# A change to a kernel

A Trainium2 kernel in raw Bass. Each change is traced through the code before it is run; then its result is given, and at the end why.

## The inputs

From the reference program:

~~~python
D_MODEL = 1024
BATCH = 1
SEQ = 256
DEPTH = 2
D_MIX = D_MODEL
D_FF = 2816
NORM_EPS = 1e-6
CONV_W = 4
A_WIDTH = 384
A_HEADS = 6
A_HEAD_DIM = A_WIDTH // A_HEADS
LRU_C = 8.0
B_WIDTH = 384
B_HEADS = 6
B_HEAD_DIM = B_WIDTH // B_HEADS
B_GROUPS = 2
B_STATE = 128
B_CHUNK = 128
B_CONV_DIM = B_WIDTH + 2 * B_GROUPS * B_STATE
B_IN = B_WIDTH + B_CONV_DIM + B_HEADS
C_WIDTH = 256
C_GROUPS = 4
C_GROUP_DIM = C_WIDTH // C_GROUPS
C_CHUNK = 128
IN_COLS = 2 * A_WIDTH + B_IN + 2 * C_WIDTH
DEPTH_2 = 1
SSM_WIDTH = D_MODEL // 2
SSM_GROUP = 16
SSM_GROUPS = SSM_WIDTH // SSM_GROUP
SSM_STATE = 64
DT_MIN = 1e-3
DT_MAX = 1e-1
CONV_CH = D_MODEL // 2
CONV_K = 3
HEAD_DIM = 64
N_HEADS = (D_MODEL // 2) // HEAD_DIM
N_KV_HEADS = 2
GQA = N_HEADS // N_KV_HEADS
ATTN_WIDTH = N_HEADS * HEAD_DIM
KV_WIDTH = N_KV_HEADS * HEAD_DIM
CMP_BLOCK = 32
SEL_BLOCK = 64
N_SELECT = 16
WINDOW = 512
CMP_HIDDEN = 256
Q_CHUNK = 64
FORCE_SCORE = 1e4
NSA_BRANCHES = 3
MIX_BRANCHES = 3
RMS_EPS = 1e-6
def setup_inputs(seed=0):
    out = dict(first_inputs(seed))
    for name, value in second_inputs(seed + 1).items():
        if name != "x":
            out[name + "_2"] = value
    return out
def setup_inputs(seed=0):
    import zlib
    import numpy as np
    out = dict(_drawn_inputs(seed))
    spreads = {}
    factors = {'lru_b_r': 26.412,
     'lru_b_i': 8.0,
     'sgu_ln_g': 3.511,
     'sgu_ln_b': 8.0,
     'mix_norm_g_2': 5.507,
     'ssm_lam_re_2': 200.0,
     'q_norm_g_2': 64.0,
     'k_norm_g_2': 64.0,
     'cmp_pe_2': 49.232,
     'ffn_norm_g_2': 45.578,
     'ssm_lam_im_2': 64.0,
     'ssm_b_re_2': 64.0,
     'ssm_b_im_2': 64.0,
     'ssm_c_re_2': 64.0,
     'ssm_c_im_2': 64.0,
     'ssm_d_2': 4.507,
     'ssm_log_dt_2': 64.0,
     'ssm_w_glu_2': 3.823,
     'cmp_w1_2': 4.454,
     'cmp_w2_2': 4.01}
    for name, (base, spread) in spreads.items():
        noise = np.random.default_rng([zlib.crc32(name.encode()), seed]).standard_normal(out[name].shape)
        drawn = base * np.exp(spread * noise) if base else spread * noise
        out[name] = jnp.asarray(drawn.astype(out[name].dtype))
    for name, factor in factors.items():
        out[name] = (out[name] * factor).astype(out[name].dtype)
    return out
~~~

## The kernel

This version passes the check below. Parts that the changes do not touch are left out, as marked.

~~~python
import concourse.bass as bass
from concourse import mybir
from concourse.alu_op_type import AluOpType as ALU
from contextlib import ExitStack
F32 = mybir.dt.float32
F32R = mybir.dt.float32r
ACT = mybir.ActivationFunctionType
AX = mybir.AxisListType
P = 128
S = 256
T = S // P
D = 1024
KD = D // P
FF = 2816
FT = FF // P
CH = 1024
# ... lines 17 to 24 left out
HD = 64
# ... lines 26 to 44 left out
D_Q, D_KVC, D_NG, D_U, D_KV, D_U3, D_MIXED = 0, 4, 8, 9, 12, 16, 17
# ... lines 46 to 51 stand in the diff
CHANNEL_CHUNK += [D_ROUNDS + c for c in range(20, 26)]
# ... lines 53 to 63 left out
TWO_PI_EXACT = 6.283185307179586
TWO_PI = 6.283185
TWO_PI_PARTS = [6.28125, 2.0 ** -9 * 0.990234375, TWO_PI_EXACT - 6.28125 - 2.0 ** -9 * 0.990234375]
MAGIC = 1.5 * 2.0 ** 23
def columns(*widths):
    at, out = 0, {}
# ... lines 70 to 78 left out
PN, NPN = columns(("cw", 12), ("ssm_d", 4), ("lre", 16), ("lim", 16), ("ldt", 16), ("c", 1024), ("q_g", HD),
                  ("k_g", 3 * HD), ("pe", 32), ("w2", 4 * HD), ("ffn_g", KD))
class Signal:
    def __init__(self, sem, per):
        self.sem, self.per, self.k = sem, per, 0
    def begin(self, round_):
        self.base, self.k = round_ * self.per, 0
    def inc(self, ins):
        ins.then_inc(self.sem, 1)
        self.k += 1
    def wait(self, eng, k):
        eng.wait_ge(self.sem, self.base + k)
    def end(self, name=""):
        assert self.k == self.per, (name, self.k, self.per)
class Place:
    def __init__(self, rounds, base, widths=None):
        self.rounds, self.base, self.widths = rounds, base, widths or {}
# ... lines 96 to 101 left out
    def later(self, rounds):
        return Place(self.rounds + rounds, self.base, self.widths)
# ... lines 104 to 148 left out
    BY_DVE2 += [f"lin{_i}", f"br{_i}"]
# ... lines 150 to 156 stand in the diff
            return ctx.enter_context(nc.sbuf_tensor(name, shape, dt))
        def sem(name):
# ... lines 159 to 169 stand in the diff
        sg = sb("sg", [P, 2, S])
        h32 = sb("h32", [P, 2, S])
        pfa = sb("pfa", [P, NPF])
        pfb = sb("pfb", [P, NPF])
        par = sb("par", [P, NPM])
# ... lines 175 to 184 left out
        rdiag = sb("rdiag", [P, P])
        small = sb("small", [P, 2])
        scope = ExitStack()
        def m1(name, shape, dt=F32):
# ... lines 189 to 194 stand in the diff
        scope = ExitStack()
# ... lines 196 to 203 left out
        zs = m1("zs", [P, T, BW])
# ... lines 205 to 210 stand in the diff
        sp_ = m1("sp_", [P, T * HEADS + AB])
# ... lines 212 to 238 left out
        pc = m1("pc", [P, T, 8, 16])
# ... lines 240 to 246 stand in the diff
        tokens_f = m1("tokens_f", [P, S])
# ... lines 248 to 251 left out
        s5p = m1("s5p", [P, 8, 16])
# ... lines 253 to 255 left out
        magic = m1("magic", [P, 2])
# ... lines 257 to 266 left out
        ohi, olo = sb("ohi", [P, 4, S], F32R), sb("olo", [P, 4, S], F32R)
        gx = sb("gx", [P, 4, S])
# ... lines 269 to 274 stand in the diff
        acc = ctx.enter_context(nc.psum_tensor("acc", [P, T, D], F32))
# ... lines 276 to 283 left out
        pfa_loaded, pfb_loaded, par_loaded = sem("pfa_loaded"), sem("pfb_loaded"), sem("par_loaded")
# ... lines 285 to 312 left out
        pads = sem("pads")
# ... lines 314 to 357 left out
        (s5a, s5v, s5m, nrm, ucopy, uhl_ready, xc32, xcs, xc_ready, qn_ready, kcn_ready, wc_ready, csm, cexp, pc_ready, tab_k, tab,
         frac_ready, smax, combined, masks, rot_ready, y5sum, y5g, y5_hi, y5_split, scanned, coef_ready, pool_step, early_gate, cz, cv_hi, cv_split, o_hi, sgl_ready,
         mix32, mix_hi, mix_lo, vstep2) = [one(n) for n in (
# ... lines 361 to 366 stand in the diff
            assert at + n <= RING
# ... lines 368 to 376 left out
        def split_lo(dve, place, cs):
            for c in cs:
                cols = used(place, c)
                dve.wait_ge(hi_ready, place.count(c))
                nc.vector.tensor_tensor(chunk(wlo, place, c)[:, cols], chunk(raw, place, c)[:, cols], chunk(whi, place, c)[:, cols].bitcast(F32),
                                        ALU.subtract).then_inc(lo_ready, 1)
        def split_lo_pool(pool, place, cs):
            pool.wait_ge(lo_ready, place.count(cs[0] - 1))
            for c in cs:
                cols = used(place, c)
                pool.wait_ge(hi_ready, place.count(c))
                nc.gpsimd.tensor_tensor(chunk(wlo, place, c)[:, cols], chunk(raw, place, c)[:, cols], chunk(whi, place, c)[:, cols].bitcast(F32),
                                        ALU.subtract).then_inc(lo_ready, 1)
# ... lines 390 to 393 left out
        def bc(ap, n):
            return ap.unsqueeze(2).broadcast_to([P, ap.shape[1], n])
# ... lines 396 to 583 left out
        def gate_of(j):
            return 3 * j - 2 if j < FT - 1 else 3 * j - 3
        def down_of(j):
            return 3 * j + 6 if j < BODY else FFN_CHUNKS - FT + j
        def pairs(o):
            return o.rearrange("p (j s n) -> p j s n", j=2, s=2)
        def ffn_pe(pe, n, q, place, turns):
# ... lines 591 to 661 left out
            for j in range(4, 6):
                gate_up(place, j, gate_of(j), drained=n * FT + j - 1)
                down(place, j - 2, down_of(j - 2), n * FT + (j - 1))
            with pe.Fori(0, (BODY - 6 + 2) // 4) as i:
                for u in range(4):
                    at = place.later(i * 2)
                    gate_up(at, 6 + u, gate_of(6 + u), drained=n * FT + i * 4 + (5 + u))
                    down(at, 4 + u, down_of(4 + u), n * FT + i * 4 + (5 + u))
            for j in range(BODY + 2 - (BODY - 4) % 4, FT):
                gate_up(place, j, gate_of(j), drained=n * FT + j - 1)
                if j - 2 < BODY:
                    down(place, j - 2, down_of(j - 2), n * FT + j - 1)
# ... lines 674 to 680 stand in the diff
                                     scale=xrstd[:, t:t + 1]).then_inc(sg_ready, 1)
            def head_high(t):
                act.wait_ge(ht_ready, n * T + (t + 1))
                nc.scalar.activation(hhi[:, 0:2, t * P:(t + 1) * P], W[t][:, 0:S].rearrange("p (j n) -> p j n", j=2), ACT.Copy).then_inc(hth_ready, 1)
            def tile(m, j, at, split):
                act.wait_ge(gr_ready, m)
                nc.scalar.activation(sg[:, j % 2, :], sg[:, j % 2, :], ACT.Silu).then_inc(sg_ready, 1)
                split_hi(act, at, split)
            act.wait_ge(head_ready, n + 1)
            head(0)
            split_hi(act, place, [4, 5])
            act.wait_ge(consumed, place.count(3) + RING)
            head(1)
            act.wait_ge(row_ready, n + 1)
            nc.scalar.activation(rrow[:, :], W[3][:, 0:S], ACT.Copy).then_inc(row_copied, 1)
            head_high(0)
# ... lines 697 to 712 stand in the diff
                                        pairs(W[t][:, :])[:, :, 1, :], ALU.mult).then_inc(h32_ready, 1)
            def head_low(t):
                dve.wait_ge(hth_ready, n * T + (t + 1))
                nc.vector.tensor_tensor(hlo[:, 0:2, t * P:(t + 1) * P], W[t][:, 0:S].rearrange("p (j n) -> p j n", j=2),
                                        hhi[:, 0:2, t * P:(t + 1) * P].bitcast(F32), ALU.subtract).then_inc(hlo_ready, 1)
            def tile(m, b, j, at, c, split, free=None):
                gate, up = gate_bank(j), up_bank(j)
                dve.wait_ge(consumed, at.count(c) + RING)
                nc.vector.tensor_reduce(sg[:, j % 2, :], both_halves(gate), AX.X, ALU.add).then_inc(gsum_ready, 1)
                dve.wait_ge(gsum_ready, b + 1)
                nc.vector.tensor_tensor(sg[:, j % 2, :], sg[:, j % 2, :], rrow[:, :], ALU.mult).then_inc(gr_ready, 1)
                split_lo(dve, at, split[:1])
                dve.wait_ge(consumed, at.count(c + 1) + RING)
                nc.vector.tensor_reduce(h32[:, j % 2, :], both_halves(up), AX.X, ALU.add).then_inc(usum_ready, 1)
                dve.wait_ge(sg_ready, m + 1)
                dve.wait_ge(usum_ready, b + 1)
                nc.vector.tensor_tensor(h32[:, j % 2, :], sg[:, j % 2, :], h32[:, j % 2, :], ALU.mult).then_inc(h32_ready, 1)
                if free is not None:
                    dve.wait_ge(consumed, at.count(free) + RING)
                dve.wait_ge(h32_ready, m + 1)
                nc.vector.tensor_copy(hhi[:, j % 4, :], h32[:, j % 2, :]).then_inc(hhi_ready, 1)
                dve.wait_ge(hhi_ready, b + 1)
                nc.vector.tensor_tensor(hlo[:, j % 4, :], h32[:, j % 2, :], hhi[:, j % 4, :].bitcast(F32), ALU.subtract).then_inc(hlo_ready, 1)
                split_lo(dve, at, split[1:])
# ... lines 737 to 743 left out
# ... lines 744 to 758 stand in the diff
# ... lines 759 to 1006 left out
            def step(ins):
                vstep.inc(ins)
                vstep.wait(dve, vstep.k)
# ... lines 1010 to 1147 left out
        def mix2_pe(pe, q, r, place, turns):
# ... lines 1149 to 1275 left out
            def states_out(pair):
# ... lines 1277 to 1280 left out
                for i in range(4):
                    for r in (2 * pair, 2 * pair + 1):
                        cre, cim = [par[:, PN["c"]][:, (2 * r + j) * 32:(2 * r + j + 1) * 32] for j in range(2)]
# ... lines 1284 to 1376 left out
                ms[-1].then_inc(consumed, 1)
# ... lines 1378 to 1383 stand in the diff
                assert BY_ACT2[evac2.k - 1] == name, (name, BY_ACT2[evac2.k - 1])
            def projected(c):
                act.wait_ge(consumed, place.count(c) + RING)
# ... lines 1387 to 1413 stand in the diff
            projected(D_Q + 3)
# ... lines 1415 to 1428 left out
            def inputs(b):
# ... lines 1430 to 1454 stand in the diff
            projected(D_KV + 3)
# ... lines 1456 to 1536 left out
            for r in range(ROUNDS):
# ... lines 1538 to 1541 left out
                for b in range(2):
                    ins = nc.scalar.activation(sm[:, t, b, 0:nkeys(t)], bank2(f"sc{r}", slice(b * S, b * S + nkeys(t))), ACT.Exp,
                                               bias=nm[:, t, b:b + 1], accum_out=rs[:, r // 4 % 2, h % 2, t, b:b + 1])
                emptied(f"sc{r}", ins)
# ... lines 1546 to 1555 stand in the diff
                    early(AHEAD + r - 12)
# ... lines 1557 to 1597 left out
        def mix2_pool(pool):
# ... lines 1599 to 1601 left out
            s5m.wait(pool, 1)
# ... lines 1603 to 1628 stand in the diff
                if r >= 2:
                    job2.wait(pool, JOB2[f"y5{r // 2 * 2 - 1}"])
                tt(rotated[:, r % 2, 1, :, :], g2[:, :, :], sinr, ALU.mult)
                rot_ready.inc(tt(rotated[:, r % 2, 0, :, :], g2[:, :, :], cosr, ALU.mult))
        def mix2_dve(dve, place):
            def step(ins):
                vstep2.inc(ins)
                vstep2.wait(dve, vstep2.k)
            def emptied(name, ins):
# ... lines 1638 to 1651 stand in the diff
                    dve.wait_ge(consumed, place.count(D_CONV[i]) + RING)
# ... lines 1653 to 1675 left out
            mean(slice(0, 8))
# ... lines 1677 to 1692 stand in the diff
                q3 = xn[:, t, 0:512].rearrange("p (h n) -> p h n", h=8)
                step(tt(q3, q3, bc(qk_rstd[:, t * 12:t * 12 + 8], HD), ALU.mult))
                qn_ready.inc(stt(out=q3, in0=q3, scalar=HD ** -0.5, in1=par[:, PN["q_g"]].unsqueeze(1).broadcast_to([P, 8, HD]), op0=ALU.mult, op1=ALU.mult))
            split_lo(dve, place, [16])
# ... lines 1697 to 1711 stand in the diff
            mean(slice(8, 12))
# ... lines 1713 to 1718 left out
            for t in range(T):
                k3 = xn[:, t, 512:768].rearrange("p (h n) -> p h n", h=4)
                step(tt(k3, k3, bc(qk_rstd[:, t * 12 + 8:t * 12 + 12], HD), ALU.mult))
                for b in range(2):
                    kb = k3[:, 2 * b:2 * b + 2, :]
                    ins = tt(kb, kb, par[:, PN["k_g"]][:, (b + 1) * HD:(b + 2) * HD].unsqueeze(1).broadcast_to([P, 2, HD]), ALU.mult)
                    if b == 0:
                        step(ins)
                    else:
# ... lines 1728 to 1756 stand in the diff
            step(nc.vector.tensor_reduce(kc_st[0:16, 0:1], sq[0:16, 0, 0:HD], AX.X, ALU.add))
            s5m.inc(ts(kc_st[0:16, 0:1], kc_st[0:16, 0:1], 1.0 / HD, EPS, ALU.mult, ALU.add))
            job2.wait(dve, JOB2["cmp1"])
            emptied("cmp1", tt(vcs, bank2("cmp1", slice(0, HD)).unsqueeze(1).broadcast_to([P, 8, HD]), bc(mask8[:, :], HD), ALU.mult))
# ... lines 1761 to 1797 left out
            def combine(j):
                job2.wait(dve, JOB2[f"pv{4 * j + 3}"])
                evac2.wait(dve, BY_ACT2.index(f"sc{4 * j + 3}") + 1)
                scale = rs[:, j % 2, :, :, :]
# ... lines 1802 to 1816 left out
            def front(r):
# ... lines 1818 to 1820 left out
# ... lines 1821 to 1827 stand in the diff
                else:
                    job2.wait(dve, JOB2[f"bu{r}"])
                b3 = bank2(f"bu{r}").rearrange("p (b n) -> p b n", b=2)
# ... lines 1831 to 1833 left out
            for r in range(ROUNDS):
# ... lines 1835 to 1837 left out
                if r:
                    rot_ready.wait(dve, r)
# ... lines 1840 to 1843 left out
                if r + 1 < ROUNDS:
# ... lines 1845 to 1852 stand in the diff
# ... lines 1853 to 1904 left out
        def _(sp):
            rows = x_in.rearrange("(t p) d -> p t d", p=P)
            for c in range(RING):
                if c % 4 == 0:
                    sp.dma_start(x[:, c // 4, :], rows[:, c // 4, :]).then_inc(x_loaded[c // 4], 16)
                sp.dma_start(chunk(raw, Place(0, 0), c), stream[c]).then_inc(arrived[c], 16)
            with sp.Fori(1, TOTAL // RING) as i:
                for c in range(RING):
                    sp.wait_ge(lo_ready, i * RING + (c - RING + 1))
                    sp.dma_start(chunk(raw, Place(0, 0), c), stream[i * RING + c]).then_inc(arrived[c], 16)
            assert TOTAL % RING == 0
            for t in range(T):
                for h in range(2):
                    sp.wait_ge(x_ready, 2 * T * 7 + 2 * t + h + 1)
                    sp.dma_start(out[t * P:(t + 1) * P, halves_of(h)], x[:, t, halves_of(h)]).then_inc(out_stored, 16)
            sp.wait_ge(out_stored, 2 * T * 16)
        @block.gpsimd
        def _(pool):
            nc.gpsimd.memset(ident[:, :], 0.0).then_inc(pads, 1)
            nc.gpsimd.memset(upper[:, :], 1.0).then_inc(pads, 1)
            nc.gpsimd.memset(maskadd[:, :], 0.0).then_inc(pads, 1)
            nc.gpsimd.memset(lnm[:, :, :], 0.0).then_inc(pads, 1)
            pool.wait_ge(pads, 4)
            nc.gpsimd.affine_select(out=ident[:, :], in_=ident[:, :], compare_op=ALU.not_equal, fill=1.0, base=0, pattern=[[-1, P]], channel_multiplier=1).then_inc(consts, 1)
            nc.gpsimd.affine_select(out=upper[:, :], in_=upper[:, :], compare_op=ALU.is_ge, fill=0.0, base=0, pattern=[[1, S]], channel_multiplier=-1).then_inc(consts, 1)
            nc.gpsimd.affine_select(out=maskadd[:, :], in_=maskadd[:, :], compare_op=ALU.is_ge, fill=NEG, base=0, pattern=[[1, S]], channel_multiplier=-1).then_inc(consts, 1)
            nc.gpsimd.memset(small[:, 0:1], -0.5).then_inc(consts, 1)
            nc.gpsimd.memset(small[:, 1:2], EPS).then_inc(consts, 1)
# ... lines 1933 to 1935 left out
            for l in range(LAYERS):
# ... lines 1937 to 1948 left out
                if l == 0:
                    for t in range(T):
                        post_pow(pool, l * 3 + 2, t)
# ... lines 1952 to 1976 stand in the diff
            nc.gpsimd.affine_select(out=mask8[:, :], in_=mask8[:, :], compare_op=ALU.is_ge, fill=0.0, base=15, pattern=[[16, 8]], channel_multiplier=-1).then_inc(consts2, 1)
            for i, fill in enumerate((NEG, 0.0)):
                nc.gpsimd.affine_select(out=cmask[:, :, i, :], in_=cmask[:, :, i, :], compare_op=ALU.is_ge, fill=fill, base=-31, pattern=[[P, T], [-32, 8]], channel_multiplier=1).then_inc(consts2, 1)
            nc.gpsimd.memset(cst[:, :], 0.0).then_inc(consts2, 1)
# ... lines 1981 to 1984 left out
        def _(act):
            act.dma_start(pre0[:, :], pf_a[0][:, PF["pre_g"]]).then_inc(pre0_loaded, 16)
# ... lines 1987 to 1993 left out
            act.dma_start(pfa[:, :], pf_a[0]).then_inc(pfa_loaded, 16)
# ... lines 1995 to 1997 left out
            for l in range(LAYERS):
                begin_mix(mixsigs.values(), l)
                mixsigs["job"].round = l
                f1, mx, f2 = layer_places(l)
                act.dma_start(par[:, :], pm[l]).then_inc(par_loaded, 16)
                act.dma_start(pfb[:, :], pf_b[l]).then_inc(pfb_loaded, 16)
                ffn_act(act, l * 2, l * 3, f1, mx)
                act.wait_ge(par_loaded, (l + 1) * 16)
                mix_enter_act(act, l * 3, l * 3 + 1, par[:, PM["pre_g"]], mx, f1.count(FFN_CHUNKS - 1), 0.5)
                act.dma_start(pfa[:, :], pf_a[l + 1]).then_inc(pfa_loaded, 16)
                mix_act(act, mx)
                act.wait_ge(pfb_loaded, (l + 1) * 16)
                ffn_enter_act(act, l * 3 + 1, l * 3 + 2, weights_b, f2, mx.count(MIX_CHUNKS - 1), 1)
# ... lines 2011 to 2017 stand in the diff
                else:
                    mix_enter_act(act, l * 3 + 2, l * 3 + 3, weights_a, following, f2.count(FFN_CHUNKS - 1), 0.5)
# ... lines 2020 to 2023 left out
        def _(dve):
# ... lines 2025 to 2033 left out
            for l in range(LAYERS):
                begin_mix(mixsigs.values(), l)
                mixsigs["job"].round = l
                f1, mx, f2 = layer_places(l)
                ffn_dve(dve, l * 2, l * 3, f1, mx)
                dve.wait_ge(par_loaded, (l + 1) * 16)
# ... lines 2040 to 2043 left out
# ... lines 2044 to 2050 stand in the diff
                    ffn_enter_dve(dve, l * 3 + 2, l * 3 + 3, pfb[:, PF["post_g"]], weights_a, following, f2.count(FFN_CHUNKS - 1), held_eps)
                else:
                    mix_enter_dve(dve, l * 3 + 2, l * 3 + 3, pfb[:, PF["post_g"]], weights_a, following, f2.count(FFN_CHUNKS - 1), held_eps)
# ... lines 2054 to 2067 left out
        def _(pe):
# ... lines 2069 to 2073 left out
            for l in range(LAYERS):
                begin_mix(mixsigs.values(), l)
                f1, mx, f2 = layer_places(l)
# ... lines 2077 to 2089 left out
def region(w):
    import numpy as np
    k, n = w.shape
    flat = w.reshape(k // P, P, n).transpose(1, 0, 2).reshape(P, -1)
    chunks = -(-flat.shape[1] // CH)
    flat = np.concatenate([flat, np.zeros((P, chunks * CH - flat.shape[1]), w.dtype)], axis=1)
# ... lines 2096 to 2152 left out
    chunks.update(zip(W1_CHUNK, [c for i in range(2) for c in region(a["cmp_w1_2"][0, i])]))
# ... lines 2154 to 2179 left out
def kernel(**inputs):
# ... lines 2181 to 2193 left out
    arrays = {
# ... lines 2195 to 2199 left out
        "pm2": mix2_params(a),
    }
    arrays = {k: np.ascontiguousarray(v) for k, v in arrays.items()}
# ... lines 2203 to 2208 stand in the diff
~~~

## The check

Each version is built for the chip and then run in the instruction-level simulator with its race detector on. The run must end, and the outputs must be finite and agree with the reference within bounds. A version can fail by a data race, a semaphore race, a deadlock, NaN or inf, wrong values, a read of memory that it has not written, or a refusal by the build. The simulator fills memory that was never written with NaN and refuses most reads of bytes that still belong to an earlier tile. The race detector takes semaphore waits and drains, with what follows from them, as order. Queue order serves between TensorE's matmuls and transposes, except in the row-tile case below; on another engine it does not order a compute instruction's write after an earlier compute instruction's read, whatever the distance. It also counts as data races, when nothing orders them, two engines on one PSUM bank and 32-partition quadrant, reads included; two matmuls from different row tiles of one tiling mode into one bank and quadrant; and two Pool instructions in which different Q7 cores both read or both write the same 16 partitions, the cores being counted from each operand's start partition. A wait on an engine's compute instruction covers its earlier compute instructions. Most reads of SBUF or PSUM bytes last written under another tensor's name are refused, padding included.

## Change 1, to the kernel above

~~~diff
--- before.py
+++ after.py
@@ -46,6 +46,9 @@
 W1_CHUNK = [D_MIXED + c for c in (0, 1, 3, 4, 6, 7, 9, 10)]
 EARLY = [(i, b) for i in range(KD) for b in range(3)][:18]
 D_ROUNDS = D_MIXED + 16
+TURN_ORDER = [2, 3, 4, 5, 6, 7, 0, 1]
+KEPT_TURNS = 2
+FIRST_TURN, TURN_STEP = 5, 4
 CHANNELS = [f"cv{s}" for s in range(12)] + [f"e{j}" for j in range(len(EARLY))]
 AHEAD = 8
 CHANNEL_CHUNK = [D_MIXED + c for c in (2, 5, 8, 11, 12, 13, 14, 15)] + [D_ROUNDS + c for c in (0, 1, 2, 4, 5, 6, 7, 9, 10, 11, 12, 14, 15, 16, 17, 19)]
@@ -150,7 +153,7 @@
 BANKED2 += _late
 BANK2.update((_name, [TURNED, SCORES, INPUTS, CHANNEL][_k % 4]) for _k, _name in enumerate(_late))
 JOB2 = {name: k + 1 for k, name in enumerate(JOBS2)}
-def block_program(nc, stream, x_in, pf_a, pf_b, pm, pm2, out):
+def block_program(nc, stream, x_in, pf_a, pf_b, pm, pm2, out, spilled):
     ctx = ExitStack()
     with ctx:
         def sb(name, shape, dt=F32):
@@ -159,11 +162,11 @@
             return ctx.enter_context(nc.semaphore(name))
         raw = sb("raw", [P, RING * CH])
         whi = sb("whi", [P, RING * CH], F32R)
+        sb("low_line", [P, 16])
         wlo = sb("wlo", [P, RING * CH], F32R)
         x = sb("x", [P, T, D])
         xn = sb("xn", [P, T, D])
         u32 = sb("u32", [P, 4, S])
-        sb("activation_line", [P, 16])
         xboth = sb("xboth", [P, KD, 2 * S], F32R)
         xhi, xlo = xboth[:, :, 0:S], xboth[:, :, S:2 * S]
         yhi, ylo = xhi, xlo
@@ -189,6 +192,7 @@
             return scope.enter_context(nc.sbuf_tensor(name, shape, dt))
         m1("hidden_line", [P, 32])
         hhi = m1("hhi", [P, HELD, S], F32R)
+        m1("hidden_low_line", [P, 16])
         hlo = m1("hlo", [P, HELD, S], F32R)
         rrow = m1("rrow", [P, S])
         scope.close()
@@ -205,6 +209,7 @@
         xdt = m1("xdt", [P, T, BW])
         m1("lru_line", [P, 32])
         yahi = m1("yahi", [P, AB, S], F32R)
+        m1("lru_low_line", [P, 16])
         yalo = m1("yalo", [P, AB, S], F32R)
         spin = m1("spin", [P, T * HEADS + AB])
         spe = m1("spe", [P, T * HEADS + AB])
@@ -240,7 +245,7 @@
         ce = m1("ce", [P, T, 8, 8])
         cst = m1("cst", [P, 8])
         table = [m1("table", [P, 2, 2, S]), par[:, NPN:NPN + 4 * S].rearrange("p (a b n) -> p a b n", a=2, b=2)]
-        frac = m1("frac", [P, 2, S])
+        frac = m1("frac", [P, 2, 2, S])
         v2, g2 = m1("v2", [P, 2, S]), m1("g2", [P, 2, S])
         rotated = m1("rotated", [P, 2, 2, 2, S])
         y5t = m1("y5t", [P, S])
@@ -269,6 +274,7 @@
         gates32 += [gx[:, j, :] for j in range(3)] + [xn[:, t, 512:768] for t in range(T)] + [xn[:, 0, 768:D]]
         sb("mixed_line", [P, 16])
         mxhi = sb("mxhi", [P, KD, S], F32R)
+        sb("mixed_low_line", [P, 16])
         mxlo = sb("mxlo", [P, KD, S], F32R)
         gsg, sgl = sb("gsg", [P, 2, 3, S]), sb("sgl", [P, 2, S])
         mt = sb("mt", [P, 3, S])
@@ -361,6 +367,8 @@
              "s5a s5v s5m nrm ucopy uhl xc32 xcs xc qn kcn wc csm cexp pc tabk tab frac smax combined masks rot y5sum y5g y5hi y5split "
              "scanned coef poolstep egate cz cvhi cvsplit ohi sgl mix32 mixhi mixlo vstep2").split()]
         consts2 = sem("consts2")
+        turns_stored, turns_loaded = sem("turns_stored"), [sem(f"turns_loaded{i}") for i in range(2)]
+        tokens_ready = sem("tokens_ready")
         block = ctx.enter_context(nc.Block())
         def chunk(tensor, place, c, n=1):
             at = place.slot(c)
@@ -674,7 +682,7 @@
             held(pe, place, [down_of(j) for j in range(BODY, FT)],
                  lambda m, t: (hhi[:, (BODY + m) % 4, t * P:(t + 1) * P], hlo[:, (BODY + m) % 4, t * P:(t + 1) * P]),
                  lambda m: pe.wait_ge(hlo_ready, n * FT + (BODY + m + 1)), turns)
-        def ffn_act(act, n, q, place, following):
+        def ffn_act(act, n, q, place, following, beside=None):
             def head(t):
                 act.wait_ge(rstd_ready, q * T + (t + 1))
                 nc.scalar.activation(sg[:, t, :].rearrange("p (j n) -> p j n", j=2), pairs(W[t][:, :])[:, :, 0, :], ACT.Silu,
@@ -697,16 +705,19 @@
             split_hi(act, place, [6])
             head_high(1)
             split_hi(act, place, [7, 8])
-            with act.Fori(0, 4) as i:
-                for u in range(4):
-                    j = 2 + u
-                    tile(n * (FT - 2) + i * 4 + (u + 1), j, place.later(i * 2), range(3 * j + 3, 3 * j + 6))
-            for j in range(18, FT - 1):
+            if beside is None:
+                with act.Fori(0, 4) as i:
+                    for u in range(4):
+                        j = 2 + u
+                        tile(n * (FT - 2) + i * 4 + (u + 1), j, place.later(i * 2), range(3 * j + 3, 3 * j + 6))
+            for j in range(18 if beside is None else 2, FT - 1):
                 tile(n * (FT - 2) + j - 1, j, place, range(3 * j + 3, 3 * j + 6))
+                if beside is not None:
+                    beside(j)
             tile(n * (FT - 2) + FT - 2, FT - 1, place, [])
             if following is not None:
                 split_hi(act, following, [0, 1])
-        def ffn_dve(dve, n, q, place, following):
+        def ffn_dve(dve, n, q, place, following, beside=None):
             def head(t):
                 dve.wait_ge(sg_ready, n * FT + t + 1)
                 nc.vector.tensor_tensor(h32[:, t, :].rearrange("p (j n) -> p j n", j=2), sg[:, t, :].rearrange("p (j n) -> p j n", j=2),
@@ -744,15 +755,19 @@
             head_low(1)
             split_lo(dve, place, [7, 8])
             dve.wait_ge(row_copied, n + 1)
-            for j in range(2, 6):
-                tile(n * FT + j, n * (FT - 2) + j - 2, j, place, gate_of(j), range(3 * j + 3, 3 * j + 6), free=down_of(j - 4) if j >= 4 else None)
-            with dve.Fori(0, 3) as i:
-                for u in range(4):
-                    j = 6 + u
-                    tile(n * FT + i * 4 + j, n * (FT - 2) + i * 4 + (j - 2), j, place.later(i * 2), gate_of(j), range(3 * j + 3, 3 * j + 6), free=down_of(j - 4))
-            for j in range(18, FT):
-                split = range(3 * j + 3, 3 * j + 6) if j < FT - 1 else []
-                tile(n * FT + j, n * (FT - 2) + j - 2, j, place, gate_of(j), split, free=down_of(j - 4))
+            def tiles(js):
+                for j in js:
+                    split = range(3 * j + 3, 3 * j + 6) if j < FT - 1 else []
+                    tile(n * FT + j, n * (FT - 2) + j - 2, j, place, gate_of(j), split, free=down_of(j - 4) if j >= 4 else None)
+                    if beside is not None:
+                        beside(j)
+            tiles(range(2, 6 if beside is None else FT))
+            if beside is None:
+                with dve.Fori(0, 3) as i:
+                    for u in range(4):
+                        j = 6 + u
+                        tile(n * FT + i * 4 + j, n * (FT - 2) + i * 4 + (j - 2), j, place.later(i * 2), gate_of(j), range(3 * j + 3, 3 * j + 6), free=down_of(j - 4))
+                tiles(range(18, FT))
             if following is not None:
                 split_lo(dve, following, [0, 1])
         def used_up(k, n):
@@ -1378,6 +1393,128 @@
             held(pe, place, [D_OUT + KD - HELD + n for n in range(HELD)],
                  lambda n, t: (mxhi[:, KD - HELD + n, t * P:(t + 1) * P], mxlo[:, KD - HELD + n, t * P:(t + 1) * P]),
                  lambda n: mix_lo.wait(pe, KD - HELD + n + 1), turns)
+        def turns_act(act, j):
+            k, at = divmod(j - FIRST_TURN, TURN_STEP)
+            pair = [2 * k, 2 * k + 1]
+            if j == 2:
+                act.wait_ge(par_loaded, 3 * 16)
+                s5a.inc(nc.scalar.activation(s5p[:, 0, :], par[:, PN["ldt"]], ACT.Exp))
+            elif j == 3:
+                s5v.wait(act, 2)
+                s5a.inc(nc.scalar.activation(s5p[:, 3, :], s5p[:, 1, :], ACT.Exp))
+            elif j == 4:
+                s5v.wait(act, 3)
+                s5a.inc(nc.scalar.activation(s5p[:, 4, :], s5p[:, 2, :], ACT.Sin, scale=TWO_PI))
+                s5a.inc(nc.scalar.activation(s5p[:, 5, :], s5p[:, 2, :], ACT.Sin, scale=TWO_PI / 2))
+                act.wait_ge(tokens_ready, 1)
+            elif k < 4 and at == 0:
+                if k:
+                    tab.wait(act, 8 * k - 4)
+                for n in pair:
+                    g = TURN_ORDER[n]
+                    for i in range(2):
+                        tab_k.inc(nc.scalar.activation(frac[:, n % 2, i, :], tokens_f[:, :], ACT.Identity, scale=s5p[:, 2, 2 * g + i:2 * g + i + 1], bias=magic[:, 0:1]))
+                tab_k.wait(act, 8 * k + 4)
+                for n in pair:
+                    for i in range(2):
+                        tab_k.inc(nc.scalar.activation(frac[:, n % 2, i, :], frac[:, n % 2, i, :], ACT.Identity, bias=magic[:, 1:2]))
+            elif k < 4 and at == 2:
+                if k == 0:
+                    wc_ready.wait(act, 1)
+                else:
+                    act.wait_ge(turns_stored, 32 * k)
+                frac_ready.wait(act, 2 * k + 2)
+                for scale, part in ((TWO_PI, 1), (TWO_PI / 2, 0)):
+                    for n in pair:
+                        tab.inc(nc.scalar.activation(table[n % 2][:, :, part, :], frac[:, n % 2], ACT.Sin, scale=scale))
+            elif k < 4 and at == 3:
+                tab.wait(act, 8 * k + 4)
+                for n in pair:
+                    o = table[n % 2][:, :, 0, :]
+                    tab.inc(nc.scalar.activation(o, o, ACT.Square))
+                tab.wait(act, 8 * k + 6)
+                for n in pair:
+                    o = table[n % 2][:, :, 0, :]
+                    tab.inc(nc.scalar.activation(o, o, ACT.Identity, scale=-2.0, bias=1.0))
+                tab.wait(act, 8 * k + 8)
+                for n in pair:
+                    if TURN_ORDER[n] >= KEPT_TURNS:
+                        act.dma_start(spilled[TURN_ORDER[n] - KEPT_TURNS], table[n % 2].rearrange("p a b n -> p (a b n)")).then_inc(turns_stored, 16)
+        def turns_dve(dve, j):
+            def step(ins):
+                vstep2.inc(ins)
+                vstep2.wait(dve, vstep2.k)
+            tt, ts, stt = nc.vector.tensor_tensor, nc.vector.tensor_scalar, nc.vector.scalar_tensor_tensor
+            sp = lambda i: s5p[:, i, :]
+            k, at = divmod(j - FIRST_TURN, TURN_STEP)
+            if j == 2:
+                dve.wait_ge(par_loaded, 3 * 16)
+                s5a.wait(dve, 1)
+                s5v.inc(tt(sp(6), par[:, PN["lim"]], sp(0), ALU.mult))
+                s5v.inc(tt(sp(1), par[:, PN["lre"]], sp(0), ALU.mult))
+                s5v.wait(dve, 2)
+                step(ts(sp(7), sp(6), 1.0 / TWO_PI_EXACT, MAGIC, ALU.mult, ALU.add))
+                step(ts(sp(7), sp(7), MAGIC, None, ALU.subtract))
+                for part in TWO_PI_PARTS:
+                    step(stt(out=sp(6), in0=sp(7), scalar=-part, in1=sp(6), op0=ALU.mult, op1=ALU.add))
+                step(ts(sp(2), sp(6), 1.0 / TWO_PI_EXACT, 0.5, ALU.mult, ALU.min))
+                s5v.inc(ts(sp(2), sp(2), -0.5, None, ALU.max))
+            elif j == 5:
+                s5a.wait(dve, 4)
+                step(tt(sp(5), sp(5), sp(5), ALU.mult))
+                step(ts(sp(5), sp(5), -2.0, 1.0, ALU.mult, ALU.add))
+                step(tt(sp(5), sp(5), sp(3), ALU.mult))
+                step(ts(sp(5), sp(5), 1.0, None, ALU.subtract))
+                step(tt(sp(4), sp(4), sp(3), ALU.mult))
+                step(tt(sp(6), par[:, PN["lre"]], par[:, PN["lre"]], ALU.mult))
+                step(tt(sp(7), par[:, PN["lim"]], par[:, PN["lim"]], ALU.mult))
+                step(tt(sp(6), sp(6), sp(7), ALU.add))
+                step(nc.vector.reciprocal(sp(6), sp(6)))
+                step(tt(sp(7), sp(5), par[:, PN["lre"]], ALU.mult))
+                step(tt(sp(0), sp(4), par[:, PN["lim"]], ALU.mult))
+                step(tt(sp(7), sp(7), sp(0), ALU.add))
+                step(tt(sp(7), sp(7), sp(6), ALU.mult))
+                step(tt(sp(0), sp(4), par[:, PN["lre"]], ALU.mult))
+                step(tt(sp(1), sp(5), par[:, PN["lim"]], ALU.mult))
+                step(tt(sp(0), sp(0), sp(1), ALU.subtract))
+                step(tt(sp(0), sp(0), sp(6), ALU.mult))
+                step(ts(sp(5), sp(0), -1.0, None, ALU.mult))
+                coef_ready.inc(ts(sp(1), sp(7), -1.0, None, ALU.mult))
+            elif k < 4 and at == 1:
+                tab_k.wait(dve, 8 * k + 8)
+                for n in (2 * k, 2 * k + 1):
+                    g = TURN_ORDER[n]
+                    for i in range(2):
+                        ins = stt(out=frac[:, n % 2, i, :], in0=tokens_f[:, :], scalar=s5p[:, 2, 2 * g + i:2 * g + i + 1], in1=frac[:, n % 2, i, :], op0=ALU.mult, op1=ALU.subtract)
+                        vstep2.inc(ins)
+                vstep2.wait(dve, vstep2.k)
+                for n in range(2):
+                    frac_ready.inc(ts(frac[:, n], frac[:, n], 0.5, -0.5, ALU.min, ALU.max))
+        def turns_pool(pool):
+            ints = frac[:, 0, 0, :].bitcast(mybir.dt.int32)
+            nc.gpsimd.iota(ints, pattern=[[1, S]], base=0, channel_multiplier=0).then_inc(pads, 1)
+            nc.gpsimd.memset(magic[:, 0:1], MAGIC).then_inc(pads, 1)
+            nc.gpsimd.memset(magic[:, 1:2], -MAGIC).then_inc(pads, 1)
+            pool.wait_ge(pads, 7)
+            nc.gpsimd.tensor_copy(tokens_f[:, :], ints).then_inc(tokens_ready, 1)
+            coef_ready.wait(pool, 1)
+            def step(ins):
+                pool_step.inc(ins)
+                pool_step.wait(pool, pool_step.k)
+            c4 = par[:, PN["c"]].rearrange("p (r i n) -> p r i n", r=16, i=2)
+            cre, cim = c4[:, :, 0, :], c4[:, :, 1, :]
+            flat = par[:, NPN:NPN + 6 * S]
+            a3, b3, d3 = [flat[:, i * 512:(i + 1) * 512].rearrange("p (r n) -> p r n", r=16) for i in range(3)]
+            tt = nc.gpsimd.tensor_tensor
+            step(tt(a3, cre, bc(s5p[:, 7, :], 32), ALU.mult))
+            step(tt(b3, cim, bc(s5p[:, 5, :], 32), ALU.mult))
+            step(tt(a3, a3, b3, ALU.add))
+            step(tt(b3, cre, bc(s5p[:, 5, :], 32), ALU.mult))
+            step(tt(d3, cim, bc(s5p[:, 1, :], 32), ALU.mult))
+            step(tt(cim, b3, d3, ALU.add))
+            step(tt(d3, a3, small[:, 0:1].unsqueeze(2).broadcast_to([P, 16, 32]), ALU.mult))
+            step(tt(d3, d3, d3, ALU.add))
+            wc_ready.inc(nc.gpsimd.tensor_copy(cre, a3))
         def mix2_act(act, place):
             def emptied(name, ins):
                 evac2.inc(ins)
@@ -1387,27 +1524,9 @@
             def copy(name, o, i):
                 emptied(name, nc.scalar.activation(o, i, ACT.Copy))
             split_hi(act, place, [4, 5])
-            def turns(g):
-                if g:
-                    tab.wait(act, 4 * g - 2)
-                for i in range(2):
-                    tab_k.inc(nc.scalar.activation(frac[:, i, :], tokens_f[:, :], ACT.Identity, scale=s5p[:, 2, 2 * g + i:2 * g + i + 1], bias=magic[:, 0:1]))
-                tab_k.wait(act, 4 * g + 2)
-                for i in range(2):
-                    tab_k.inc(nc.scalar.activation(frac[:, i, :], frac[:, i, :], ACT.Identity, bias=magic[:, 1:2]))
-            def tables(g):
-                o = table[g % 2]
-                if g == 1:
-                    wc_ready.wait(act, 1)
-                frac_ready.wait(act, g + 1)
-                if g >= 2:
-                    rot_ready.wait(act, 2 * g - 2)
-                tab.inc(nc.scalar.activation(o[:, :, 1, :], frac[:, :, :], ACT.Sin, scale=TWO_PI))
-                tab.inc(nc.scalar.activation(o[:, :, 0, :], frac[:, :, :], ACT.Sin, scale=TWO_PI / 2))
-                tab.wait(act, 4 * g + 2)
-                tab.inc(nc.scalar.activation(o[:, :, 0, :], o[:, :, 0, :], ACT.Square))
-                tab.wait(act, 4 * g + 3)
-                tab.inc(nc.scalar.activation(o[:, :, 0, :], o[:, :, 0, :], ACT.Identity, scale=-2.0, bias=1.0))
+            def load_turns(g):
+                rot_ready.wait(act, 2 * g - 2)
+                act.dma_start(table[g % 2].rearrange("p a b n -> p (a b n)"), spilled[g - KEPT_TURNS]).then_inc(turns_loaded[g % 2], 16)
             job2.wait(act, JOB2["q0"])
             copy("q0", xn[:, 0, 0:512], bank2("q0"))
             split_hi(act, place, range(6, 9))
@@ -1430,25 +1549,15 @@
                 projected(D_U + b)
                 copy(f"u{b}", uT[:, b, :], bank2(f"u{b}", slice(0, S)))
                 split_hi(act, place, [15 + b])
-            act.wait_ge(par_loaded, 3 * 16)
-            s5a.inc(nc.scalar.activation(s5p[:, 0, :], par[:, PN["ldt"]], ACT.Exp))
-            s5v.wait(act, 2)
-            s5a.inc(nc.scalar.activation(s5p[:, 3, :], s5p[:, 1, :], ACT.Exp))
             inputs(0)
-            s5v.wait(act, 3)
-            s5a.inc(nc.scalar.activation(s5p[:, 4, :], s5p[:, 2, :], ACT.Sin, scale=TWO_PI))
-            s5a.inc(nc.scalar.activation(s5p[:, 5, :], s5p[:, 2, :], ACT.Sin, scale=TWO_PI / 2))
             inputs(1)
-            act.wait_ge(consts2, 10)
-            turns(0)
+            act.wait_ge(consts2, 9)
             inputs(2)
             for w in range(2):
                 xc32.wait(act, w + 1)
                 xcs.inc(nc.scalar.activation(xchi[:, w], xc[:, w], ACT.Copy))
             masks.inc(nc.scalar.activation(identr[:, :], ident[:, :], ACT.Copy))
             masks.inc(nc.scalar.activation(maskr[:, :], y5t[:, 0:P], ACT.Copy))
-            tables(0)
-            turns(1)
             job2.wait(act, JOB2["kv0"])
             copy("kv0", xn[:, 0, 512:], bank2("kv0"))
             split_hi(act, place, range(18, 21))
@@ -1546,10 +1655,8 @@
                 if r == 0:
                     job2.wait(act, JOB2["pct"])
                     copy("pct", pcT[:, :, :].rearrange("p t n -> p (t n)"), bank2("pct", slice(0, S)))
-                if t == 0 and h + 1 < 8:
-                    tables(h + 1)
-                if t == 1 and h + 2 < 8:
-                    turns(h + 2)
+                if t == 0 and KEPT_TURNS <= h + 1 < 8:
+                    load_turns(h + 1)
                 if AHEAD + r < 12:
                     conv(AHEAD + r)
                 else:
@@ -1603,26 +1710,9 @@
             mean_pow(rstds[:, :, 0:8], means[:, :, 0:8], 8)
             s5m.wait(pool, 2)
             mean_pow(rstds[:, :, 8:12], means[:, :, 8:12], 4)
-            coef_ready.wait(pool, 1)
-            def step(ins):
-                pool_step.inc(ins)
-                pool_step.wait(pool, pool_step.k)
-            c4 = par[:, PN["c"]].rearrange("p (r i n) -> p r i n", r=16, i=2)
-            cre, cim = c4[:, :, 0, :], c4[:, :, 1, :]
-            flat = par[:, NPN:NPN + 6 * S]
-            a3, b3, d3 = [flat[:, i * 512:(i + 1) * 512].rearrange("p (r n) -> p r n", r=16) for i in range(3)]
-            tt = nc.gpsimd.tensor_tensor
-            step(tt(a3, cre, bc(s5p[:, 7, :], 32), ALU.mult))
-            step(tt(b3, cim, bc(s5p[:, 5, :], 32), ALU.mult))
-            step(tt(a3, a3, b3, ALU.add))
-            step(tt(b3, cre, bc(s5p[:, 5, :], 32), ALU.mult))
-            step(tt(d3, cim, bc(s5p[:, 1, :], 32), ALU.mult))
             s5m.wait(pool, 3)
             nrm.inc(nc.gpsimd.tensor_tensor(kc_st[0:16, 1:2], kc_st[0:16, 0:1], halves[0:16, 0:1], ALU.pow))
-            step(tt(cim, b3, d3, ALU.add))
-            step(tt(d3, a3, small[:, 0:1].unsqueeze(2).broadcast_to([P, 16, 32]), ALU.mult))
-            step(tt(d3, d3, d3, ALU.add))
-            wc_ready.inc(nc.gpsimd.tensor_copy(cre, a3))
+            tt = nc.gpsimd.tensor_tensor
             for r in range(ROUNDS):
                 cosr, sinr = [table[r // 2 % 2][:, r % 2, i, :].unsqueeze(1).broadcast_to([P, 2, S]) for i in range(2)]
                 scanned.wait(pool, 2 * r + 2)
@@ -1638,14 +1728,8 @@
                 vec2.inc(ins)
                 assert BY_DVE2[vec2.k - 1] == name, (name, BY_DVE2[vec2.k - 1])
             tt, ts, stt = nc.vector.tensor_tensor, nc.vector.tensor_scalar, nc.vector.scalar_tensor_tensor
-            sp = lambda i: s5p[:, i, :]
             split_lo(dve, place, [4, 5])
             split_lo(dve, place, range(6, 10))
-            def fraction(g):
-                for i in range(2):
-                    tab_k.wait(dve, 4 * g + 4)
-                    step(stt(out=frac[:, i, :], in0=tokens_f[:, :], scalar=s5p[:, 2, 2 * g + i:2 * g + i + 1], in1=frac[:, i, :], op0=ALU.mult, op1=ALU.subtract))
-                frac_ready.inc(ts(frac[:, :, :], frac[:, :, :], 0.5, -0.5, ALU.min, ALU.max))
             def conv(i):
                 j = i // 3
                 if i % 3 == 1:
@@ -1677,16 +1761,6 @@
             split_lo(dve, place, range(10, 14))
             split_lo(dve, place, [14])
             dve.wait_ge(par_loaded, (LAYERS + 1) * 16)
-            s5a.wait(dve, 1)
-            s5v.inc(tt(sp(6), par[:, PN["lim"]], sp(0), ALU.mult))
-            s5v.inc(tt(sp(1), par[:, PN["lre"]], sp(0), ALU.mult))
-            s5v.wait(dve, 2)
-            step(ts(sp(7), sp(6), 1.0 / TWO_PI_EXACT, MAGIC, ALU.mult, ALU.add))
-            step(ts(sp(7), sp(7), MAGIC, None, ALU.subtract))
-            for part in TWO_PI_PARTS:
-                step(stt(out=sp(6), in0=sp(7), scalar=-part, in1=sp(6), op0=ALU.mult, op1=ALU.add))
-            step(ts(sp(2), sp(6), 1.0 / TWO_PI_EXACT, 0.5, ALU.mult, ALU.min))
-            s5v.inc(ts(sp(2), sp(2), -0.5, None, ALU.max))
             split_lo(dve, place, [15])
             nrm.wait(dve, 1)
             for t in range(T):
@@ -1697,15 +1771,13 @@
             for w in range(2):
                 evac2.wait(dve, BY_ACT2.index(f"kvc{2 * w + 1}") + 1)
                 xc32.inc(tt(xc[:, w], xc[:, w], bc(par[:, PN["pe"]][:, w * 16:(w + 1) * 16], 16), ALU.add))
-            dve.wait_ge(consts2, 10)
-            fraction(0)
+            dve.wait_ge(consts2, 9)
             split_lo(dve, place, [17])
             for w in range(2):
                 xcs.wait(dve, w + 1)
                 xc_ready.inc(tt(xclo[:, w], xc[:, w], xchi[:, w].bitcast(F32), ALU.subtract))
             evac2.wait(dve, BY_ACT2.index("kv0") + 1)
             squared(0, slice(512, 768), 4, 8)
-            fraction(1)
             split_lo(dve, place, range(18, 21))
             evac2.wait(dve, BY_ACT2.index("kv1") + 1)
             squared(1, slice(512, 768), 4, 8)
@@ -1728,29 +1800,8 @@
                         qn_ready.inc(ins)
             split_lo(dve, place, range(26, 29))
             conv(1)
-            split_lo(dve, place, [29, 30])
-            s5a.wait(dve, 4)
-            step(tt(sp(5), sp(5), sp(5), ALU.mult))
-            step(ts(sp(5), sp(5), -2.0, 1.0, ALU.mult, ALU.add))
-            step(tt(sp(5), sp(5), sp(3), ALU.mult))
-            step(ts(sp(5), sp(5), 1.0, None, ALU.subtract))
-            step(tt(sp(4), sp(4), sp(3), ALU.mult))
-            step(tt(sp(6), par[:, PN["lre"]], par[:, PN["lre"]], ALU.mult))
-            step(tt(sp(7), par[:, PN["lim"]], par[:, PN["lim"]], ALU.mult))
-            step(tt(sp(6), sp(6), sp(7), ALU.add))
-            step(nc.vector.reciprocal(sp(6), sp(6)))
-            step(tt(sp(7), sp(5), par[:, PN["lre"]], ALU.mult))
-            split_lo(dve, place, [31])
+            split_lo(dve, place, range(29, 32))
             conv(2)
-            step(tt(sp(0), sp(4), par[:, PN["lim"]], ALU.mult))
-            step(tt(sp(7), sp(7), sp(0), ALU.add))
-            step(tt(sp(7), sp(7), sp(6), ALU.mult))
-            step(tt(sp(0), sp(4), par[:, PN["lre"]], ALU.mult))
-            step(tt(sp(1), sp(5), par[:, PN["lim"]], ALU.mult))
-            step(tt(sp(0), sp(0), sp(1), ALU.subtract))
-            step(tt(sp(0), sp(0), sp(6), ALU.mult))
-            step(ts(sp(5), sp(0), -1.0, None, ALU.mult))
-            coef_ready.inc(ts(sp(1), sp(7), -1.0, None, ALU.mult))
             split_lo(dve, place, range(32, 35))
             evac2.wait(dve, BY_ACT2.index("cmp0") + 1)
             step(tt(sq[0:16, 0, 0:HD], kcn[0:16, 0, :], kcn[0:16, 0, :], ALU.mult))
@@ -1821,7 +1872,10 @@
                 if r >= 2:
                     evac2.wait(dve, BY_ACT2.index(f"sc{r - 2}") + 1)
                 smax.inc(nc.vector.tensor_reduce(nm[:, t, :], bank2(f"sc{r}").rearrange("p (b n) -> p b n", b=2)[:, :, 0:nk], AX.X, ALU.max, negate=True))
-                tab.wait(dve, 4 * h + 4)
+                if h < KEPT_TURNS:
+                    tab.wait(dve, 32)
+                else:
+                    dve.wait_ge(turns_loaded[h % 2], 16 * (h // 2))
                 cosr, sinr = [table[h % 2][:, t, i, :].unsqueeze(1).broadcast_to([P, 2, S]) for i in range(2)]
                 if r % 4 == 3:
                     dve.wait_ge(consumed, place.count(D_B[r // 4]) + RING)
@@ -1845,8 +1899,6 @@
                     front(r + 1)
                 if r % 4 == 0 and r:
                     s5_sum(r // 4 - 1)
-                if r % 2 == 1 and r < 12:
-                    fraction((r + 3) // 2)
                 if AHEAD + r < 12:
                     conv(AHEAD + r)
                 split_lo(dve, place, SPLIT_AFTER[r])
@@ -1952,25 +2004,21 @@
                     for t in range(T):
                         norm_pow(pool, l * 3 + 3, t)
                 else:
+                    turns_pool(pool)
                     for t in range(T):
                         post_pow(pool, l * 3 + 2, t)
                         norm_pow(pool, l * 3 + 3, t)
             pool.wait_ge(x_ready, 2 * T * 6)
-            ints = frac[:, 0, :].bitcast(mybir.dt.int32)
-            nc.gpsimd.iota(ints, pattern=[[1, S]], base=0, channel_multiplier=0).then_inc(pads, 1)
             nc.gpsimd.memset(y5t[:, 0:P], 0.0).then_inc(pads, 1)
             nc.gpsimd.memset(mask8[:, :], 1.0).then_inc(pads, 1)
             nc.gpsimd.memset(cmask[:, :, 0, :], 0.0).then_inc(pads, 1)
             nc.gpsimd.memset(cmask[:, :, 1, :], 1.0).then_inc(pads, 1)
             nc.gpsimd.memset(halves[:, :], -0.5).then_inc(pads, 1)
-            nc.gpsimd.memset(magic[:, 0:1], MAGIC).then_inc(pads, 1)
-            nc.gpsimd.memset(magic[:, 1:2], -MAGIC).then_inc(pads, 1)
             nc.gpsimd.memset(zpad[:, 0:2], 0.0).then_inc(consts2, 1)
             nc.gpsimd.memset(pc[:, :, :, :], 0.0).then_inc(consts2, 1)
             nc.gpsimd.memset(kT[:, :, :, :], 0.0).then_inc(consts2, 1)
             nc.gpsimd.memset(kcT[:, :], 0.0).then_inc(consts2, 1)
             pool.wait_ge(pads, 12)
-            nc.gpsimd.tensor_copy(tokens_f[:, :], ints).then_inc(consts2, 1)
             nc.gpsimd.affine_select(out=y5t[:, 0:P], in_=y5t[:, 0:P], compare_op=ALU.is_ge, fill=NEG, base=0, pattern=[[-1, P]], channel_multiplier=1).then_inc(consts2, 1)
             nc.gpsimd.affine_select(out=mask8[:, :], in_=mask8[:, :], compare_op=ALU.is_ge, fill=0.0, base=0, pattern=[[-16, 8]], channel_multiplier=1).then_inc(pads, 1)
             pool.wait_ge(pads, 13)
@@ -2011,7 +2059,7 @@
                 following = layer_places(1)[0] if l == 0 else mix2_place
                 if l == LAYERS - 1:
                     act.dma_start(par[:, 0:NPN], pm2).then_inc(par_loaded, 16)
-                ffn_act(act, l * 2 + 1, l * 3 + 2, f2, following)
+                ffn_act(act, l * 2 + 1, l * 3 + 2, f2, following, None if l == 0 else lambda j: turns_act(act, j))
                 act.wait_ge(pfa_loaded, (l + 2) * 16)
                 if l == 0:
                     ffn_enter_act(act, l * 3 + 2, l * 3 + 3, weights_a, following, f2.count(FFN_CHUNKS - 1), 0.5)
@@ -2044,7 +2092,7 @@
                 dve.wait_ge(pfb_loaded, (l + 1) * 16)
                 ffn_enter_dve(dve, l * 3 + 1, l * 3 + 2, par[:, PM["post_g"]], weights_b, f2, mx.count(MIX_CHUNKS - 1), [EPS, EPS])
                 following = layer_places(1)[0] if l == 0 else mix2_place
-                ffn_dve(dve, l * 2 + 1, l * 3 + 2, f2, following)
+                ffn_dve(dve, l * 2 + 1, l * 3 + 2, f2, following, None if l == 0 else lambda j: turns_dve(dve, j))
                 dve.wait_ge(pfa_loaded, (l + 2) * 16)
                 dve.wait_ge(peps_ready, l * 2 + 2)
                 if l == 0:
@@ -2203,6 +2251,7 @@
     nc = bacc.Bacc("TRN2", target_bir_lowering=False, num_devices=1)
     args = [nc.dram_tensor(k, v.shape, F32, kind="ExternalInput").ap() for k, v in arrays.items()]
     out = nc.dram_tensor("out", (S, D), F32, kind="ExternalOutput").ap()
-    block_program(nc, *args, out)
+    spilled = nc.dram_tensor("spilled", (len(TURN_ORDER) - KEPT_TURNS, P, 4 * S), F32).ap()
+    block_program(nc, *args, out, spilled)
     r = run(nc, [arrays], core_ids=[0])
     return r.results[0]["out"].reshape(1, S, D)
~~~

### Trace

1. Hunks in order.
 - Constants: `TURN_ORDER`, `KEPT_TURNS = 2`, `FIRST_TURN, TURN_STEP = 5, 4`.
 - `block_program` takes a DRAM tensor `spilled`.
 - 64-byte line tensors are added before `wlo`, `hlo`, `yalo`, `mxlo`; `activation_line` goes.
 - `frac` grows from [P,2,S] to [P,2,2,S].
 - New semaphores: `turns_stored`, `turns_loaded[2]`, `tokens_ready`.
 - `ffn_act` and `ffn_dve` get a `beside` callback; with it the tile loops are unrolled.
 - `turns_act`, `turns_dve`, `turns_pool` hold the S5 parameters, the rotation tables and the C-weight products.
 - `mix2_act` loads tables by `load_turns`; `mix2_pool` and `mix2_dve` lose the moved blocks; the table wait in the rounds changes.
 - Pool start-up: iota, magic memsets and the token copy move; `consts2` waits go from 10 to 9.
 - The second FFN of layer 1 passes the callbacks; `spilled` is made with shape (6, P, 4S).

2. Unrolled FFN. In the old ACT loop, i=0, u=0 gives m = n*20+1 with j=2; the new one gives n*20+j-1 = +1. At i=3, u=3 the old m is +16 with real j=17; the new one is 17-1=16. DVE: old b at i=2, u=3 is n*22+8+9 = +17; new j=17 gives +17. Four tiles take 12 chunks while the loop adds 2 rounds, so RING is 6, and chunk index 3j+3 with the plain place names the same count. `free` starts at j=4 and the last tile has an empty split, as before. Indices agree.

3. Callback schedule. ACT calls j=2..20, DVE j=2..21. `divmod(j-5, 4)`: j=5..8 is k=0, 9..12 is k=1, 13..16 is k=2, 17..20 is k=3. ACT reaches at=3 of k=3 at j=20, its last call. j=21 is k=4 on DVE and does nothing. On DVE, j=2 gives (-1,1) but the `j == 2` arm is tested first; j=3 and 4 give at=2 and 3, which DVE has no arm for. ACT tests 2, 3 and 4 first too.

4. Can the callbacks deadlock with the tiles? ACT tile j splits chunks 3j+3..3j+5, which need slots freed by 3j-3..3j-1. Those are down(j-3), gate(j) and up(j), all consumed on work that does not need DVE's callback j. Their `raw` loads need `lo_ready` up to 3j-1, made in DVE tile j-2. Thus ACT always reaches callback j without DVE passing its own. DVE callback 2 waits `s5a` 1 from ACT callback 2; ACT 3 waits `s5v` 2 and ACT 4 waits `s5v` 3, both from DVE 2. DVE 5 waits `s5a` 4 = 1+1+2, done in ACT 4. DVE 6 waits `tab_k` 8 from ACT 5. ACT 7 waits `frac_ready` 2 from DVE 6 and `wc_ready` from Pool. No cycle.

5. Pool in that chain. `tokens_ready` follows `pads` 7 = 4+3, and nothing in `turns_pool` before it waits on FFN tiles. Pool then waits `coef_ready` (DVE 5), computes, and goes on to `post_pow`, needed only after the FFN. ACT 7 waits for Pool after DVE 5, so this closes.

6. `frac` counts. k=0: ACT makes `tab_k` 4, waits 4, makes 8; DVE waits 8, does four `stt`, waits `vstep2`, makes `frac_ready` 2. k=1: 12 then 16, waits 8+4 and 8+8. k=3: 28 and 32. ACT overwrites `frac` at k=1 after `tab` 4, the sines of k=0; at k=3 after 20. DVE's clamp is covered because ACT waited `frac_ready` 2k+2. The iota integers in `frac[:, 0, 0, :]` are read by the Pool copy before `tokens_ready`, which ACT waits for at j=4. The `magic` memsets are inside the same chain.

7. Table counts. Each k makes four sines, two squares, two identities: `tab` 4, 6, 8 at k=0; the waits 8k+4, 8k+6, 8k+8 match; the end is 32. DVE waits 32 for h<2. n=6,7 are g=0,1, in `table[0]` and `table[1]`, which is where h%2 looks. Every g in the order has the parity of its n, so the loaded halves match too. Part 0 is 1-2sin² of half the angle, part 1 the sine, as in the removed code.

8. Stores. Two per k for k=0..2, 16 each: 32, 64, 96. ACT waits 32k before rewriting a table. The Trainium skill's DMA page warns that a partial count of a shared semaphore shows nothing; here each wait equals the total of all stores issued so far, so all landed. Stores are issued after `tab` 8k+8, so the activations have completed.

9. Loads. `load_turns(2)` at r=2 waits `rot_ready` 2: Pool has finished rounds 0 and 1, the last readers of `table[0]`. Pool waited `scanned`, which follows DVE's multiplications by the same table. g=7 at r=12 waits 12. Does the DRAM read follow the DRAM write? ACT's wait for 96 at j=19 precedes every load. `turns_loaded[h%2]` must reach 16*(h//2): h=2 and 3 want 16, h=6 and 7 want 48, three loads per half. The next load on one half needs `rot_ready` from rounds that consumed the previous one, so two are never in flight on one semaphore. Pool's reads come after `scanned`, behind the DVE wait.

10. `par` overlap. `table[1]` is NPN..NPN+1023; the products a3, b3 are in it and d3 is at NPN+1024 on. ACT's first sine waits `wc_ready` 1, after `cre` was copied from a3. d3 survives. `pm2` fills only 0:NPN, so the DMA never touches the table. DVE and ACT wait `par_loaded` 48 before reading; Pool follows through `coef_ready`. The DVE read of `PM["post_g"]` belongs to the entry before this FFN. Pool writes the upper columns only after DVE callback 5, behind all of layer 1's mixing.

11. s5p order. Pool reads rows 7, 5, 1 after `coef_ready`; ACT and DVE keep reading row 2, which nothing rewrites. DVE's chain at j=5 waits on `vstep2` at each step, and row 3 is covered by `s5a` 4.

12. Start-up counts. `pads`: 4+3, then `y5t`, `mask8`, two `cmask`, `halves` = 12; the later 13 stays right. `consts2`: 4 memsets, `y5t`, `mask8`, two `cmask`, `cst` = 9, and both printed waits say 9. A further wait in unprinted lines cannot be seen.

13. Do the mix2 buffers share bytes with the live `hhi`, `hlo`, `rrow`? The `m1` scopes may reuse one area, and the old iota stood behind `x_ready` 2*T*6 while the new one does not. With four slots implied by `j % 4`, the FFN scope holds about 9.3 KiB (64+128 bytes of lines, 4096*2, 1024). `frac`, `table`, `tokens_f`, `s5p` and `magic` are allocated after lines 212 to 238, which are left out and declare the earlier mix2 buffers. Their offsets cannot be formed. This stays open, and no printed line shows an overlap.

14. Smaller points. The `frac` growth is 2 KiB; the total cannot be formed. The Signal counters are shared between `turns_dve` and `mix2_dve`; a `begin` between them is not printed. `table[n % 2].rearrange` is called on a tensor for n even; the printed lines nowhere show it refused. All new compute operands are in SBUF from partition 0, and Pool touches no PSUM.

15. Weighing. Counts, waits, parities and DMA ordering all close. The riskiest new accesses are the writes of `frac` and `table` during the FFN, whose separation from `hhi` rests on unprinted offsets; next is the reload of a table, closed by `rot_ready.wait(act, 2 * g - 2)` and the wait for 96 stores. No printed line gives a failure, so the forecast is a pass, with a data race in the shared area as the remaining risk.

Verdict before the run: it passes the check (chance of passing: 75 in 100).

### Result

The version passed the check.

## Why change 1 passed

A near version failed with a semaphore race:

~~~text
SemaphoreRace: Activation (I-2217) increments semaphore 224:turns_loaded from 16 to 32 and is not ordered after DVE (I-5367)'s wait for it >= 16, which can be met by Activation (I-2194) (incremented it to 16) and also by this update: on hardware the wait may pass after either.
~~~

From that version to this one:

~~~diff
--- before.py
+++ after.py
@@ -368,5 +368,5 @@
              "scanned coef poolstep egate cz cvhi cvsplit ohi sgl mix32 mixhi mixlo vstep2").split()]
         consts2 = sem("consts2")
-        turns_stored, turns_loaded = sem("turns_stored"), sem("turns_loaded")
+        turns_stored, turns_loaded = sem("turns_stored"), [sem(f"turns_loaded{i}") for i in range(2)]
         tokens_ready = sem("tokens_ready")
         block = ctx.enter_context(nc.Block())
@@ -1527,5 +1527,5 @@
             def load_turns(g):
                 rot_ready.wait(act, 2 * g - 2)
-                act.dma_start(table[g % 2].rearrange("p a b n -> p (a b n)"), spilled[g - KEPT_TURNS]).then_inc(turns_loaded, 16)
+                act.dma_start(table[g % 2].rearrange("p a b n -> p (a b n)"), spilled[g - KEPT_TURNS]).then_inc(turns_loaded[g % 2], 16)
             job2.wait(act, JOB2["q0"])
             copy("q0", xn[:, 0, 0:512], bank2("q0"))
@@ -1876,5 +1876,5 @@
                     tab.wait(dve, 32)
                 else:
-                    dve.wait_ge(turns_loaded, 16 * (h - KEPT_TURNS + 1))
+                    dve.wait_ge(turns_loaded[h % 2], 16 * (h // 2))
                 cosr, sinr = [table[h % 2][:, t, i, :].unsqueeze(1).broadcast_to([P, 2, S]) for i in range(2)]
                 if r % 4 == 3:
~~~

The weak place is the reload of the tables. Queue order on the ACT queue does not order the completions of two DMAs, so a count that either of them can fill does not separate them.

In the near version all six loads increment one `turns_loaded`. `load_turns(3)` waits only for `rot_ready` 4, rounds 0 to 3. DVE's wait for 16 for h=2 comes in round 4. The second load can therefore be in flight before that wait, and nothing orders it after the first load's completion; the message names this: an increment from 16 to 32, not ordered after a wait for >= 16. The message does not name the loads; g=2 and g=3 are the likely pair. The DMA page gives the same rule for the chip: early engine completions of a second DMA can fill the count of the first.

This version has one semaphore per table, `turns_loaded[g % 2]`, and waits for `16 * (h // 2)`. The next load on the same semaphore is g+2. Its `rot_ready.wait(act, 2 * g - 2)`, with g+2 put in, asks for 2g+2, so rounds 2g and 2g+1 are finished, and DVE's waits for load g with them. The printed waits chain through `scanned`, whose increments are left out. No two loads on one semaphore are then in flight. The counts 16, 32, 48 agree with three loads per half.

The trace in hindsight. The forecast was right. Step 9 decided it: "two are never in flight on one semaphore", with three loads per half. Two slips: step 13 says "about 9.3 KiB", but 64 + 128 + 8192 + 1024 is 9408 bytes, or 9.2 KiB. Step 2 calls n*22+8+9 the old `b` of the DVE tile, but it is the first argument, `m`; `b` is n*20+8+7 = +15, and the new n*20+17-2 gives the same, so the indices still agree. The pass settles the doubts of step 14 about the space total and `rearrange` on a tensor and, for the simulator only, the doubt of step 13 about mix2 buffers over `hhi` and those of steps 12 and 14 about unprinted `consts2` waits and a missing `begin`. Step 13 rested on left-out lines and a guessed four slots. Step 9 also leaned on left-out `scanned` increments.

To carry over. When DMA reloads of a double buffer are added, check for each completion wait that the next DMA on the same semaphore is issued only after that wait has passed, or after the DMAs that the wait counts have completed; a buffer-reuse wait guards only its own half, so where neither order holds across the halves, one semaphore per half is a cure.
